# Expert phase: two weight slabs per half-width slot multiplied in plain fp32, one-pass scatter in those slots, paired-row layout for the down weights

A Trainium2 kernel in raw Bass, reviewed for correctness before it was run.

## The reference

~~~python
import math
import jax, jax.numpy as jnp
from jax import lax
import numpy as np
D_MODEL = 1024
BATCH = 1
SEQ = 256
DEPTH = 2
MEM_LEN = 256
EPS = 1e-6
SB_HEADS = 8
SB_HEAD_DIM = 64
SB_WIDTH = SB_HEADS * SB_HEAD_DIM
SB_BLOCK = 128
GLA_HEADS = 4
GLA_DK = 64
GLA_DV = 128
GLA_KW = GLA_HEADS * GLA_DK
GLA_VW = GLA_HEADS * GLA_DV
GLA_GATE_RANK = 16
GLA_GATE_TAU = 16.0
GLA_CHUNK = 64
CA_HEADS = 4
CA_HEAD_DIM = 128
CA_WIDTH = CA_HEADS * CA_HEAD_DIM
N_BRANCH = 3
IN_SPLITS = (SB_WIDTH, SB_WIDTH, SB_WIDTH, GLA_KW, GLA_KW, GLA_VW, GLA_GATE_RANK, GLA_VW, CA_WIDTH, N_BRANCH * D_MODEL)
IN_WIDTH = 3 * SB_WIDTH + 2 * GLA_KW + 2 * GLA_VW + GLA_GATE_RANK + CA_WIDTH + N_BRANCH * D_MODEL
D_FF = 2816
N_EXPERTS = 8
TOP_K = 2
D_FF_EXPERT = 3584
N_DENSE = (DEPTH + 1) // 2
N_MOE = DEPTH // 2
kernel_name = 'hybrid_sb_gla_memxattn_moe_trunk'
def rms_norm(x, g):
    xf = x.astype(jnp.float32)
    y = xf * lax.rsqrt(jnp.mean(xf * xf, axis=-1, keepdims=True) + EPS)
    return (y * g.astype(jnp.float32)).astype(x.dtype)
def split_heads(t, n):
    b, s, w = t.shape
    return t.reshape(b, s, n, w // n).transpose(0, 2, 1, 3)
def merge_heads(t):
    b, h, s, d = t.shape
    return t.transpose(0, 2, 1, 3).reshape(b, s, h * d)
def stick_breaking_attention(q, k, v):
    s_len, d = q.shape[2], q.shape[3]
    scale = d ** -0.5
    outs = []
    for i in range(s_len // SB_BLOCK):
        q0 = i * SB_BLOCK
        q1 = q0 + SB_BLOCK
        qb = q[:, :, q0:q1].astype(jnp.float32)
        kb = k[:, :, :q1].astype(jnp.float32)
        z = jnp.einsum('bhtd,bhsd->bhts', qb, kb) * scale
        causal = jnp.arange(q1)[None, :] < jnp.arange(q0, q1)[:, None]
        log_beta = jax.nn.log_sigmoid(z)
        log_1m_beta = jnp.where(causal, log_beta - z, 0.0)
        tail = lax.cumsum(log_1m_beta, axis=3, reverse=True) - log_1m_beta
        w = jnp.where(causal, jnp.exp(log_beta + tail), 0.0)
        outs.append(jnp.einsum('bhts,bhsd->bhtd', w.astype(v.dtype), v[:, :, :q1]))
    return jnp.concatenate(outs, axis=2)
def gla_chunked(q, k, v, log_a):
    b_, h_, s_len, dk = q.shape
    dv = v.shape[-1]
    c = GLA_CHUNK
    n = s_len // c
    qf = q.astype(jnp.float32).reshape(b_, h_, n, c, dk) * (dk ** -0.5)
    kf = k.astype(jnp.float32).reshape(b_, h_, n, c, dk)
    vf = v.astype(jnp.float32).reshape(b_, h_, n, c, dv)
    cum = jnp.cumsum(log_a.astype(jnp.float32).reshape(b_, h_, n, c, dk), axis=3)
    cum_last = cum[:, :, :, -1:, :]
    q_dec = qf * jnp.exp(cum)
    k_inv = kf * jnp.exp(-cum)
    k_end = kf * jnp.exp(cum_last - cum)
    tri = jnp.tril(jnp.ones((c, c), dtype=bool))
    scores = jnp.where(tri, jnp.einsum('bhnid,bhnjd->bhnij', q_dec, k_inv), 0.0)
    o_intra = jnp.einsum('bhnij,bhnjv->bhniv', scores, vf)
    kv_chunk = jnp.einsum('bhnjd,bhnjv->bhndv', k_end, vf)
    decay_chunk = jnp.exp(cum_last[:, :, :, 0, :])
    def step(state, inp):
        dec, kv = inp
        return dec[..., None] * state + kv, state
    _, states = lax.scan(step, jnp.zeros((b_, h_, dk, dv), jnp.float32),
                         (jnp.moveaxis(decay_chunk, 2, 0), jnp.moveaxis(kv_chunk, 2, 0)))
    states = jnp.moveaxis(states, 0, 2)
    o_inter = jnp.einsum('bhnid,bhndv->bhniv', q_dec, states)
    return (o_intra + o_inter).reshape(b_, h_, s_len, dv).astype(v.dtype)
def memory_cross_attention(q, mk, mv):
    d = q.shape[-1]
    s = jnp.einsum('bhtd,bhmd->bhtm', q.astype(jnp.float32), mk.astype(jnp.float32)) * (d ** -0.5)
    p = jax.nn.softmax(s, axis=-1)
    return jnp.einsum('bhtm,bhmd->bhtd', p.astype(mv.dtype), mv)
def hybrid_mixer(x, mem, norm_g, w_in, sb_q_g, sb_k_g, gla_a_up, gla_a_b, gla_o_g, ca_q_g, ca_k_g,
                 mem_norm_g, w_mem_kv, w_br_sb, w_br_gla, w_br_ca, w_out):
    b_, s_len, dm = x.shape
    h = rms_norm(x, norm_g)
    proj = h @ w_in
    offsets = np.cumsum(IN_SPLITS)[:-1].tolist()
    sb_q, sb_k, sb_v, g_q, g_k, g_v, g_a, g_r, ca_q, gates = jnp.split(proj, offsets, axis=-1)
    q_a = rms_norm(split_heads(sb_q, SB_HEADS), sb_q_g)
    k_a = rms_norm(split_heads(sb_k, SB_HEADS), sb_k_g)
    o_a = merge_heads(stick_breaking_attention(q_a, k_a, split_heads(sb_v, SB_HEADS)))
    log_a = jax.nn.log_sigmoid((g_a @ gla_a_up + gla_a_b).astype(jnp.float32)) / GLA_GATE_TAU
    o_b = gla_chunked(split_heads(g_q, GLA_HEADS), split_heads(g_k, GLA_HEADS),
                      split_heads(g_v, GLA_HEADS), split_heads(log_a, GLA_HEADS))
    o_b = merge_heads(rms_norm(o_b, gla_o_g)) * jax.nn.silu(g_r)
    mkv = rms_norm(mem, mem_norm_g) @ w_mem_kv
    m_k, m_v = jnp.split(mkv, 2, axis=-1)
    q_c = rms_norm(split_heads(ca_q, CA_HEADS), ca_q_g)
    k_c = rms_norm(split_heads(m_k, CA_HEADS), ca_k_g)
    o_c = merge_heads(memory_cross_attention(q_c, k_c, split_heads(m_v, CA_HEADS)))
    g = jax.nn.sigmoid(gates.astype(jnp.float32)).astype(x.dtype).reshape(b_, s_len, N_BRANCH, dm)
    merged = g[:, :, 0] * (o_a @ w_br_sb) + g[:, :, 1] * (o_b @ w_br_gla) + g[:, :, 2] * (o_c @ w_br_ca)
    return merged @ w_out
def swiglu(h, w_gate_up, w_down):
    gt, up = jnp.split(h @ w_gate_up, 2, axis=-1)
    return (jax.nn.silu(gt) * up) @ w_down
def moe_swiglu(h, w_router, w_gate_up, w_down):
    b_, s_len, dm = h.shape
    t = h.reshape(-1, dm)
    logits = (t @ w_router).astype(jnp.float32)
    top_val, top_idx = lax.top_k(logits, TOP_K)
    top_w = jax.nn.softmax(top_val, axis=-1)
    combine = jnp.sum(jax.nn.one_hot(top_idx, N_EXPERTS, dtype=jnp.float32) * top_w[..., None], axis=1)
    combine = combine.astype(t.dtype)
    y = jnp.zeros_like(t)
    for e in range(N_EXPERTS):
        y = y + combine[:, e:e + 1] * swiglu(t, w_gate_up[e], w_down[e])
    return y.reshape(b_, s_len, dm)
def setup_inputs(seed: int = 0) -> dict:
    key = jax.random.key(seed)
    ks = jax.random.split(key, 24)
    f32 = jnp.float32
    L = DEPTH
    def nrm(k, shape, fan_in):
        return jax.random.normal(k, shape, f32) * (fan_in ** -0.5)
    def gain(k, shape):
        return 1.0 + 0.1 * jax.random.normal(k, shape, f32)
    return {
        'x': jax.random.normal(ks[0], (BATCH, SEQ, D_MODEL), f32),
        'mem': jax.random.normal(ks[1], (BATCH, MEM_LEN, D_MODEL), f32),
        'mix_norm_g': gain(ks[2], (L, D_MODEL)),
        'w_in': nrm(ks[3], (L, D_MODEL, IN_WIDTH), D_MODEL),
        'sb_q_g': gain(ks[4], (L, SB_HEAD_DIM)),
        'sb_k_g': gain(ks[5], (L, SB_HEAD_DIM)),
        'gla_a_up': nrm(ks[6], (L, GLA_GATE_RANK, GLA_KW), GLA_GATE_RANK),
        'gla_a_b': 0.1 * jax.random.normal(ks[7], (L, GLA_KW), f32),
        'gla_o_g': gain(ks[8], (L, GLA_DV)),
        'ca_q_g': gain(ks[9], (L, CA_HEAD_DIM)),
        'ca_k_g': gain(ks[10], (L, CA_HEAD_DIM)),
        'mem_norm_g': gain(ks[11], (L, D_MODEL)),
        'w_mem_kv': nrm(ks[12], (L, D_MODEL, 2 * CA_WIDTH), D_MODEL),
        'w_br_sb': nrm(ks[13], (L, SB_WIDTH, D_MODEL), SB_WIDTH),
        'w_br_gla': nrm(ks[14], (L, GLA_VW, D_MODEL), GLA_VW),
        'w_br_ca': nrm(ks[15], (L, CA_WIDTH, D_MODEL), CA_WIDTH),
        'w_out': nrm(ks[16], (L, D_MODEL, D_MODEL), D_MODEL),
        'ffn_norm_g': gain(ks[17], (L, D_MODEL)),
        'ff_w_gate_up': nrm(ks[18], (N_DENSE, D_MODEL, 2 * D_FF), D_MODEL),
        'ff_w_down': nrm(ks[19], (N_DENSE, D_FF, D_MODEL), D_FF),
        'moe_w_router': nrm(ks[20], (N_MOE, D_MODEL, N_EXPERTS), D_MODEL),
        'moe_w_gate_up': nrm(ks[21], (N_MOE, N_EXPERTS, D_MODEL, 2 * D_FF_EXPERT), D_MODEL),
        'moe_w_down': nrm(ks[22], (N_MOE, N_EXPERTS, D_FF_EXPERT, D_MODEL), D_FF_EXPERT),
    }
def reference(x, mem, mix_norm_g, w_in, sb_q_g, sb_k_g, gla_a_up, gla_a_b, gla_o_g, ca_q_g, ca_k_g,
              mem_norm_g, w_mem_kv, w_br_sb, w_br_gla, w_br_ca, w_out, ffn_norm_g,
              ff_w_gate_up, ff_w_down, moe_w_router, moe_w_gate_up, moe_w_down):
    for layer in range(DEPTH):
        x = x + hybrid_mixer(x, mem, mix_norm_g[layer], w_in[layer], sb_q_g[layer], sb_k_g[layer],
                             gla_a_up[layer], gla_a_b[layer], gla_o_g[layer], ca_q_g[layer], ca_k_g[layer],
                             mem_norm_g[layer], w_mem_kv[layer], w_br_sb[layer], w_br_gla[layer],
                             w_br_ca[layer], w_out[layer])
        h = rms_norm(x, ffn_norm_g[layer])
        j = layer // 2
        if layer % 2 == 0:
            x = x + swiglu(h, ff_w_gate_up[j], ff_w_down[j])
        else:
            x = x + moe_swiglu(h, moe_w_router[j], moe_w_gate_up[j], moe_w_down[j])
    return x
_drawn_inputs = setup_inputs
def setup_inputs(seed=0):
    import zlib
    import numpy as np
    out = dict(_drawn_inputs(seed))
    spreads = {}
    factors = {'ca_q_g': 2.844}
    for name, (base, spread) in spreads.items():
        noise = np.random.default_rng([zlib.crc32(name.encode()), seed]).standard_normal(out[name].shape)
        drawn = base * np.exp(spread * noise) if base else spread * noise
        out[name] = __import__('jax').numpy.asarray(drawn.astype(out[name].dtype))
    for name, factor in factors.items():
        out[name] = (out[name] * factor).astype(out[name].dtype)
    return out
~~~

## The kernel before

This version passed the check below.

Parts that the change does not touch are left out, as marked.

~~~python
from contextlib import ExitStack
import concourse.bass as bass
from concourse import mybir
F32 = mybir.dt.float32
F32R = mybir.dt.float32r
I32 = mybir.dt.int32
U32 = mybir.dt.uint32
ALU = mybir.AluOpType
ACT = mybir.ActivationFunctionType
AX = mybir.AxisListType
P = 128
SEQ, DM, MEM = 256, 1024, 256
NT = SEQ // P
KT = DM // P
LAYERS = 2
EPS = 1e-6
BW = 512
SB_HEADS, SB_DH = 8, 64
GLA_HEADS, GLA_DK, GLA_DV, GLA_CHUNK, GATE_RANK, GATE_TAU = 4, 64, 128, 64, 16, 16.0
CA_HEADS, CA_DH = 4, 128
BRANCHES = 3
D_FF, EXPERTS, D_EXP = 2816, 8, 3584
C_SBQ, C_SBK, C_SBV, C_GQK, C_GV = 0, BW, 2 * BW, 3 * BW, 4 * BW
C_GA = C_GV + GLA_HEADS * GLA_DV
C_GR = C_GA + GATE_RANK
C_CAQ = C_GR + GLA_HEADS * GLA_DV
C_GATE = C_CAQ + CA_HEADS * CA_DH
SLAB = 1024
RAW, SPLIT = 5, 5
AHEAD = SPLIT - 1
CA_DELAY = 6
GROUP = 4
EXP_SLAB = 2048
EXP_RAW, EXP_RING, LATE = 14, 6, 1
FF_BLOCKS = [(c, min(BW, D_FF - c)) for c in range(0, D_FF, BW)]
FF_PARTS = [FF_BLOCKS[:3], FF_BLOCKS[3:]]
FF_KT = 3 * BW // P
STEP = [(c, min(DM, D_EXP - c)) for c in range(0, D_EXP, DM)]
STEPS = len(STEP)
GU = [KT * w // EXP_SLAB for _, w in STEP]
DN = [w // P * DM // EXP_SLAB for _, w in STEP]
EXP_SLABS = sum(2 * a + b for a, b in zip(GU, DN))
HT = DM // P
HT_END = STEP[-1][1] // P
assert EXP_SLABS % EXP_RAW == 0
UNSPLIT = ()
def ring_plan(few):
    plan, holders = [], [n - EXP_RING for n in range(EXP_RING)]
    for j in range(EXP_SLABS):
        if few and j in UNSPLIT:
            plan.append(None)
            continue
        place = sum(x is not None for x in plan) % EXP_RING
        plan.append((place, holders[place]))
        holders[place] = j
    assert holders == [EXP_SLABS - EXP_RING + n for n in range(EXP_RING)]
    return plan
RINGS = {few: ring_plan(few) for few in (False, True)}
def column(n):
    return slice(n, n + 1) if type(n) is int else bass.ds(n, 1)
def is_first(i):
    return type(i) is int and i == 0
def counted(few, j):
    return 2 if j + 1 < EXP_SLABS and RINGS[few][j + 1] is None else 1
CAP, FEW = P, P // 2
FEW_SLOTS = 3
OVER = 3
SLOTS = EXPERTS + OVER
TURNS = 4
BIAS = 32
GAINS = 16 * LAYERS * 9
class Product:
    def __init__(self, name, layer, kind, lhs, slabs, width, banks, taker):
        self.name, self.layer, self.kind, self.lhs = name, layer, kind, lhs
        self.slabs, self.width, self.banks, self.taker = slabs, width, banks, taker
        n = len(slabs)
        if name.startswith("branch") or name == "out":
            sizes = [min(GROUP, n - i) for i in range(0, n, GROUP)]
        elif name == "ff_down":
            sizes = [GROUP] + [1] * (n - 2 * GROUP) + [GROUP]
        else:
# ... lines 82 to 86 left out
def product_table(w_in, w_mem_kv, w_br, w_out, ff_gu, ff_down):
# ... lines 88 to 97 left out
    turn = [0]
    def cols(name, layer, w, c, width, lhs, taker, pair=None):
        if pair is None:
            pair = turn[0] % 2
# ... lines 102 to 132 left out
def trunk(nc, x_in, mem_in, mix_norm_g, w_in, sb_q_g, sb_k_g, gla_a_up, gla_a_b, gla_o_g, ca_q_g,
# ... lines 134 to 138 left out
    PRE = len(flat)
# ... lines 140 to 142 left out
    with ExitStack() as ctx:
        def sb(name, shape, dt=F32):
            return ctx.enter_context(nc.sbuf_tensor(name, shape, dt))
        def sem(name):
            return ctx.enter_context(nc.semaphore(name))
# ... lines 148 to 165 left out
        with ExitStack() as trunk_only:
            def early(name, shape, dt=F32):
                return trunk_only.enter_context(nc.sbuf_tensor(name, shape, dt))
# ... lines 169 to 185 left out
            hn = early("hn", [P, NT, DM])
            xt0 = early("xt0", [P, 2, KT, SEQ], F32R)
            r1 = early("r1", [P, 8192], F32R)
            a_up = early("a_up", [BIAS + 1, LAYERS, GLA_HEADS * GLA_DK])
        with nc.sbuf_tensor("exp_raw_a", [P, 10, EXP_SLAB], F32) as exp_raw_a:
            pass
        exp_lo_a = sb("exp_lo_a", [P, 10, EXP_SLAB], F32R)
        hs = sb("hs", [P, DM])
        exp_hi = sb("exp_hi", [P, EXP_RING, EXP_SLAB], F32R)
        low_part = sb("low_part", [P, DM], F32R)
        with nc.sbuf_tensor("exp_raw_b", [P, 4, EXP_SLAB], F32) as exp_raw_b:
            pass
        exp_lo_b = sb("exp_lo_b", [P, 4, EXP_SLAB], F32R)
        xg = sb("xg", [P, 2, KT, P], F32R)
        with nc.sbuf_tensor("route_x", [P, NT, KT, P], F32) as route_x:
            pass
        hts = sb("hts", [P, 2, HT, P], F32R)
        with nc.sbuf_tensor("xg_tok", [P, DM], F32) as xg_tok:
            pass
        hts_end = sb("hts_end", [P, 2, HT_END, P], F32R)
        sel = sb("sel", [P, NT, P])
        selT = sb("selT", [P, SEQ], F32R)
        small = sb("small", [P, 1024])
        fold = sb("fold", [P, P], F32R)
        ysp = hts[:, :, :, :].rearrange("p s k c -> p s (k c)")
        xt1 = r1[:, 0:4096].rearrange("p (s k t) -> p s k t", s=2, k=KT)
        ot = [r1[:, 4096 + 2048 * i:6144 + 2048 * i].rearrange("p (s k t) -> p s k t", s=2, k=4)
              for i in range(2)]
        ht = r1[:, 0:2 * FF_KT * SEQ].rearrange("p (s k t) -> p s k t", s=2, k=FF_KT)
        def view(a, *dims):
# ... lines 216 to 218 left out
            v = scr[:, a:a + n]
            names = "abc"[:len(dims)]
            if len(dims) == 1:
                return v
# ... lines 223 to 242 left out
        E = EXPERTS
# ... lines 244 to 258 left out
        pa = ctx.enter_context(nc.psum_tensor("pa", [P, 4 * BW], F32))
        ps = ctx.enter_context(nc.psum_tensor("ps", [P, 4 * BW], F32))
# ... lines 261 to 307 left out
        W_RAW_SLOT, GATES_SLOT, XT_SLOT, HN_SLOT = 8, 10, 11, 13
        assert len(exp_slots) == EXP_RAW
        h_rows = nc.dram_tensor("h_rows", [SEQ, DM], F32)
# ... lines 311 to 315 left out
        def in_order(side_work, product, alone):
            waiting = []
            def side():
                while waiting:
# ... lines 320 to 322 left out
                    except StopIteration:
                        waiting.pop(0)
            def finish(name=None):
                while waiting and (name is None or any(n == name for n, _ in waiting)):
                    side()
            alone["start"]()
            for p in table:
# ... lines 330 to 344 left out
                for name, work in side_work(p):
                    waiting.insert(0 if name == "head" else len(waiting), (name, work))
            finish()
        first_gate = [p for p in table if p.name == "ff_gate"][0]
# ... lines 349 to 352 left out
        NORMED = ("mem_k", "sb_q", "sb_k", "ca_q")
# ... lines 354 to 384 left out
        LEFT, RIGHT = slice(0, BW), slice(BW, DM)
        LEFT_K, RIGHT_K = slice(0, KT // 2), slice(KT // 2, KT)
# ... lines 387 to 407 left out
        def _(sp):
            for t in range(NT):
                sp.dma_start(hn[:, t, :], memory_in[:, t, :]).then_inc(first_tile[t], 16)
            for s, src in enumerate(flat):
                if s == 2:
                    sp.dma_start(xs[:, :, :], tokens).then_inc(x_loaded, 16)
                if s == 8 * RAW:
                    sp.dma_start(route_w[:, :, :], moe_router[0].rearrange("(k p) n -> p k n", p=P))\
                        .then_inc(route_loaded, 16)
                if s >= RAW:
                    sp.wait_ge(lo_ready, s - RAW + 1)
                dst = raw_slot(s)[:, 0:sizes[s]]
                if len(src.shape) == 3:
                    dst = dst.rearrange("p (k n) -> p k n", k=src.shape[1])
                sp.dma_start(dst, src).then_inc(raw_ready[s % RAW], 16)
            def expert_slabs(e, i):
                gate_up = moe_gate_up[0].rearrange("e (k p) n -> e p k n", p=P)
                down = moe_down[0].rearrange("e (k p) n -> e p k n", p=P)
                j = 0
                def load(src, n):
                    nonlocal j
                    if not is_first(i) or j >= EXP_RAW:
                        sp.wait_ge(slab_used, i * EXP_SLABS + (PRE + j - EXP_RAW + 1))
                    if j == W_RAW_SLOT:
                        sp.wait_ge(lo_ready, PRE)
                    if j == GATES_SLOT:
                        sp.wait_ge(norm_done, NT * (3 * LAYERS))
                    if j == XT_SLOT:
                        sp.wait_ge(slab_used, PRE)
                    if j == HN_SLOT:
                        sp.wait_ge(gathered, 2)
                        sp.wait_ge(h_stored, 16)
                    dst = exp_slots[j % EXP_RAW].rearrange("p (k n) -> p k n", k=n)
                    sp.dma_start(dst, src).then_inc(more_ready[j % EXP_RAW], 16)
                    j += 1
                def cols(c, w):
                    n = EXP_SLAB // w
                    for k in range(0, KT, n):
                        load(gate_up[bass.ds(e, 1), :, k:k + n, c:c + w]
                             .rearrange("e p k n -> p (e k) n"), n)
                def rows(s):
                    c, w = STEP[s]
                    n = EXP_SLAB // DM
                    for k in range(c // P, (c + w) // P, n):
                        load(down[bass.ds(e, 1), :, k:k + n, :].rearrange("e p k n -> p (e k) n"),
                             n)
                for s, (c, w) in enumerate(STEP):
                    cols(c, w)
                    cols(D_EXP + c, w)
                    if s > 0:
                        rows(s - 1)
                rows(STEPS - 1)
            sp.wait_ge(merge_step, NT * BRANCHES * LAYERS)
            expert_slabs(0, 0)
            sp.wait_ge(r_table, 1)
            slots = sp.value_load(slot_i[0:1, 0:1], min_val=EXPERTS, max_val=SLOTS)
            with sp.Fori(1, slots) as i:
                e = sp.value_load(slot_i[0:1, bass.ds(i + 1, 1)], min_val=0, max_val=EXPERTS - 1)
                expert_slabs(e, i)
            for t in range(NT):
# ... lines 468 to 665 left out
        def _(act):
# ... lines 667 to 695 left out
            def turned(dst, banks, t):
# ... lines 697 to 699 left out
                act.activation(dst[:, 0, :, t * P:(t + 1) * P],
                               banks[:, t * DM:(t + 1) * DM].rearrange("p (k t) -> p k t", k=KT),
                               ACT.Copy).then_inc(turn_hi, 1)
            def start():
                for t in range(NT):
# ... lines 705 to 737 left out
            def edge(p, at):
# ... lines 739 to 745 left out
                elif last_out(p) and at == "tile1":
                    route_left(0, 1)
            def bank(p, t):
                b = min(p.banks)
                return pa[:, (b + t) * BW:(b + t) * BW + p.width]
# ... lines 751 to 799 left out
            def sb_work(l):
                for c in range(SB_HEADS // 2):
# ... lines 802 to 816 left out
                    visit()
                    act.activation(ot[0][:, 0, c, :], ps[:, 0:SEQ], ACT.Copy).then_inc(sb_hi, 1)
                    yield
            def gla_work(l):
# ... lines 821 to 858 left out
                for t in range(NT):
                    act.activation(ot[1][:, 0, :, t * P:(t + 1) * P],
                                   ps[:, t * BW:(t + 1) * BW].rearrange("p (h t) -> p h t", h=4),
                                   ACT.Copy, scale=head_gains[:, l, 2:3]).then_inc(gla_hi, 1)
                yield
            def ca_work(l):
# ... lines 865 to 879 left out
                act.activation(pT[:, 0, :, :].rearrange("p h t -> p (h t)"), ps[:, 0:2 * BW],
                               ACT.Copy).then_inc(ca_pt, 1)
                yield
                yield
                visit()
                act.activation(ot[0][:, 0, :, :].rearrange("p h t -> p (h t)"), ps[:, 0:2 * BW],
                               ACT.Copy).then_inc(ca_hi, 1)
                yield
            blocks = 0
            def ff_work(width, k0):
# ... lines 890 to 893 left out
                for t in range(NT):
                    act.activation(ht[:, 0, k0:k0 + n, t * P:(t + 1) * P],
                                   ps[:, t * BW:t * BW + width].rearrange("p (k t) -> p k t", k=n),
                                   ACT.Copy).then_inc(ff_hi, 1)
                yield
            def side_work(p):
                l = p.layer
                for name in side_names(p):
                    yield name, (head_work() if name == "head" else sb_work(l) if name == "sb"
                                 else gla_work(l) if name == "gla" else ca_work(l) if name == "ca"
                                 else ff_work(p.width, hidden_tile(p)))
            in_order(side_work, product, {"start": start, "memory": memory, "x_norm": x_norm,
                                          "x_turn": x_turn, "ffn_tokens": ffn_norm})
            act.preload_act_table_set("exp_and_others")
            j = 0
            def expert_split(i, few, used, at_most=EXP_SLABS):
                nonlocal j
                while j < at_most:
                    if RINGS[few][j] is not None:
                        place, holder = RINGS[few][j]
                        if holder >= used - LATE:
                            return
                        act.wait_ge(more_ready[j % EXP_RAW], i * (16 * EXP_SLABS // EXP_RAW)
                                    + 16 * (j // EXP_RAW + 1))
                        act.wait_ge(slab_used, i * EXP_SLABS + (PRE + holder + 1))
                        act.activation(exp_hi[:, place, :], exp_slots[j % EXP_RAW], ACT.Copy)\
                            .then_inc(hi_ready, counted(few, j))
                    j += 1
            act.wait_ge(slab_used, PRE)
            expert_split(0, False, 0, 1)
            act.wait_ge(taken["rows"], residual("out", LAYERS - 1, 1))
            square(xs, 1)
            route_left(1, 2)
            expert_split(0, False, 0, 4)
            for c, half in enumerate((LEFT_K, RIGHT_K)):
                act.wait_ge(gathered, c + 1)
                act.activation(xg[:, 0, half, :], ps[:, DM + c * BW:DM + (c + 1) * BW]
                               .rearrange("p (k c) -> p k c", c=P), ACT.Copy).then_inc(xg_hi, 1)
            expert_split(0, False, 0)
            act.wait_ge(r_gap, 1)
            act.activation(wd, wd, ACT.Exp).then_inc(r_wd, 1)
            act.preload_act_table_set("silu_and_others")
            def tokens_hi(n, few):
                act.wait_ge(gathered, n + 1)
                w = FEW if few else P
                act.activation(xg[:, 0, :, 0:w],
                               ps[:, DM:2 * DM].rearrange("p (k c) -> p k c", k=KT)[:, :, 0:w],
                               ACT.Copy).then_inc(xg_hi, 1)
            def expert(i, few, next_few, folds=0):
                nonlocal j
# ... lines 944 to 950 left out
                def low(s, up):
                    w = STEP[s][1]
                    act.wait_ge(slab_used, at + (PRE + used))
                    act.wait_ge(low_folded, folds + (2 * s + up))
                    act.activation(low_part[:, 0:w], pa[:, up * DM:up * DM + w], ACT.Copy)\
                        .then_inc(low_ready, 1)
                def silu(s):
# ... lines 958 to 960 left out
                    else:
                        act.wait_ge(slab_used, at + (PRE + used))
                    act.activation(hs[:, 0:w], pa[:, 0:w], ACT.Silu).then_inc(e_silu, 1)
                def hidden_hi(s):
                    act.wait_ge(e_turned, i * STEPS + (s + 1))
                    dst, src = (hts, ps[:, DM:2 * DM]) if s < STEPS - 1 else \
                        (hts_end, pa[:, BW:2 * BW])
                    w = FEW if few else P
                    act.activation(dst[:, 0, :, 0:w],
                                   src.rearrange("p (k c) -> p k c", c=P)[:, :, 0:w], ACT.Copy)\
                        .then_inc(e_hi, 1)
                def choice_hi():
                    act.wait_ge(selt_turned, i + 1)
                    act.activation(selT[:, :], ps[:, DM:DM + SEQ], ACT.Copy).then_inc(selt_ready, 1)
                if not is_first(i):
                    expert_split(i, few, 0)
                    act.wait_ge(slab_used, at + PRE)
                    act.activation(ysp[:, 0, :], ps[:, 0:DM], ACT.Copy).then_inc(y_hi, 1)
                for s in range(STEPS):
                    half = GU[s] // 2
                    uses(GU[s])
                    if few:
                        low(s, 0)
                        if s > 1:
                            hidden_hi(s - 1)
                        uses(half)
                        if s == 1:
                            hidden_hi(s - 1)
                        silu(s)
                        uses(half)
# ... lines 991 to 1019 left out
            with act.Fori(7, slots) as i:
                expert(i, False, False)
            act.wait_ge(slab_used, slots * EXP_SLABS + PRE)
            for c in range(0, DM, BW):
                act.activation(ysp[:, 0, c:c + BW], ps[:, c:c + BW], ACT.Copy).then_inc(y_hi, 1)
        @block.vector
        def _(dve):
# ... lines 1027 to 1033 left out
            def splits_until(n):
                nonlocal done
                while done < min(n, PRE):
                    s, w = done, sizes[done]
                    dve.wait_ge(hi_ready, s + 1)
                    dve.tensor_tensor(w_lo[:, s % SPLIT, 0:w], raw_slot(s)[:, 0:w],
                                      w_hi[:, s % SPLIT, 0:w].bitcast(F32), ALU.subtract)\
                        .then_inc(lo_ready, 1)
                    done += 1
            visits = 0
# ... lines 1044 to 1232 left out
            def sb_work(l):
                for c in range(SB_HEADS // 2):
# ... lines 1235 to 1244 left out
                    visit()
                    dve.tensor_scalar(sb_w, z, 0.0, None, ALU.min).then_inc(sb_min, 1)
                    dve.wait_ge(sb_min, k + 1)
                    dve.sem_inc(side_free, 1)
# ... lines 1249 to 1397 left out
            strongest(1)
            link(dve.tensor_copy(topi, topu[:, :, :]))
            dve.wait_ge(r_const, 1)
            both = [P, 2, NT, E]
            link(dve.tensor_tensor(picks, iota_e.unsqueeze(1).unsqueeze(1).broadcast_to(both),
                                   topi[:, :, 0:2].rearrange("p t c -> p c t").unsqueeze(3)
                                   .broadcast_to(both), ALU.is_equal))
            dve.tensor_tensor(assign, pick1, pick2, ALU.add).then_inc(r_assign, 1)
            j = 0
            def expert_split(i, few, used, at_most=EXP_SLABS):
                nonlocal j
                while j < at_most:
                    if RINGS[few][j] is not None:
                        place, holder = RINGS[few][j]
                        if holder >= used - LATE:
                            return
                        dve.wait_ge(hi_ready, i * EXP_SLABS + (PRE + j + 1))
                        dve.tensor_tensor(exp_lo[j % EXP_RAW], exp_slots[j % EXP_RAW],
                                          exp_hi[:, place, :].bitcast(F32), ALU.subtract)\
                            .then_inc(lo_ready, counted(few, j))
                    j += 1
            dve.wait_ge(route_pos, 1)
            link(dve.scalar_tensor_tensor(out=pos, in0=pa[:, BW:BW + NT * E]
                                          .rearrange("p (t e) -> p t e", t=NT), scalar=1.0,
                                          in1=assign, op0=ALU.add, op1=ALU.mult))
            for t in range(NT):
                dve.tensor_scalar(sel[:, t, :], iota_c[:, :], pos[:, t, 0:1], None,
                                  ALU.is_equal).then_inc(sel_ready, 1)
            dve.wait_ge(route_count, 1)
            link(dve.tensor_copy(count, pa[:, 3 * BW:3 * BW + E]))
            expert_split(0, False, 0, 1)
            for c, half in enumerate((LEFT_K, RIGHT_K)):
                dve.wait_ge(xg_hi, c + 1)
                dve.tensor_tensor(xg[:, 1, half, :], ps[:, DM + c * BW:DM + (c + 1) * BW]
                                  .rearrange("p (k c) -> p k c", c=P),
                                  xg[:, 0, half, :].bitcast(F32), ALU.subtract).then_inc(xg_lo, 1)
            expert_split(0, False, 0, 2)
            link(dve.memset(slot_pos, 0.0))
# ... lines 1436 to 1438 left out
            def tokens_lo(n, few):
# ... lines 1440 to 1442 left out
                dve.tensor_tensor(dst,
                                  ps[:, DM:2 * DM].rearrange("p (k c) -> p k c", k=KT)[:, :, 0:w],
                                  xg[:, 0, :, 0:w].bitcast(F32), ALU.subtract).then_inc(xg_lo, 1)
            def slot_tables():
                dve.sem_inc(added, NT)
# ... lines 1448 to 1505 left out
            tables = slot_tables()
            def output_lo(n):
                dve.wait_ge(y_hi, n)
                dve.tensor_tensor(ysp[:, 1, :], ps[:, 0:DM], ysp[:, 0, :].bitcast(F32),
                                  ALU.subtract).then_inc(y_lo, 1)
            def add_slot(i):
                for t in range(NT):
                    dve.wait_ge(scattered, i * NT + (t + 1))
                    q = (1 - t) * DM
                    dve.scalar_tensor_tensor(out=xs[:, t, :], in0=ps[:, q:q + DM],
# ... lines 1516 to 1518 left out
            def expert(i, few, next_few, folds=0):
# ... lines 1520 to 1529 left out
                def hidden(s):
# ... lines 1531 to 1533 left out
                    else:
                        dve.wait_ge(slab_used, at + (PRE + used))
                    dve.wait_ge(e_silu, i * STEPS + (s + 1))
                    dve.tensor_tensor(hs[:, 0:w], pa[:, DM:DM + w], hs[:, 0:w], ALU.mult)\
                        .then_inc(e_h, 1)
                def hidden_lo(s):
                    dve.wait_ge(e_hi, i * STEPS + (s + 1))
                    dst, src = (hts, ps[:, DM:2 * DM]) if s < STEPS - 1 else \
                        (hts_end, pa[:, BW:2 * BW])
                    w = FEW if few else P
                    lo = dst[:, 0, :, FEW:P] if few else dst[:, 1, :, :]
                    dve.tensor_tensor(lo, src.rearrange("p (k c) -> p k c", c=P)[:, :, 0:w],
                                      dst[:, 0, :, 0:w].bitcast(F32), ALU.subtract)\
                        .then_inc(e_lo, 1)
                def choose_next():
                    dve.wait_ge(selt_turned, i + 1)
                    for t in range(NT):
                        dve.tensor_scalar(sel[:, t, :], (iota_few if next_few else iota_c)[:, :],
                                          slot_pos[:, t, column(i + 1)], None,
                                          ALU.is_equal).then_inc(sel_ready, 1)
                def name_tokens():
                    dve.wait_ge(token_found, i + 1)
                    dve.tensor_copy(token_of[:, :], ps[:, DM:DM + 1]).then_inc(token_ready, 1)
                if not is_first(i):
                    expert_split(i, few, 0)
                    output_lo(i)
                for s in range(STEPS):
                    half = GU[s] // 2
                    if few and s == 1:
                        uses(half)
                        hidden(0)
                        choose_next()
                        uses(half)
                        uses(half)
                        hidden_lo(0)
                        uses(half)
                        uses(DN[0])
                        name_tokens()
# ... lines 1572 to 1574 left out
                    if s > 0:
                        hidden_lo(s - 1)
                    elif not is_first(i):
                        add_slot(i)
                    uses(GU[s])
# ... lines 1580 to 1614 left out
            for c in range(2):
                cols = slice(c * BW, (c + 1) * BW)
                dve.wait_ge(y_hi, slots + c)
                dve.tensor_tensor(ysp[:, 1, cols], ps[:, cols], ysp[:, 0, cols].bitcast(F32),
                                  ALU.subtract).then_inc(y_lo, 1)
            add_slot(slots)
        @block.tensor
        def _(pe):
# ... lines 1623 to 1677 left out
            def merged_turn(l, t):
                pe.wait_ge(merge_step, NT * (BRANCHES * (l + 1) - 1) + t + 1)
                turn_tokens(False, ps, t)
            def passes(dst, hi, lo, m_hi, m_lo, first, last):
                pe.matmul(dst, hi, m_hi, start=first, stop=False)
                pe.matmul(dst, hi, m_lo, start=False, stop=False)
                return pe.matmul(dst, lo, m_hi, start=False, stop=last)
            def product(p, side, finish):
                if p.name.startswith("branch"):
                    pe.wait_ge(branch_lo, BRANCHES * p.layer + int(p.name[-1]) + 1)
                lhs = lhs_of[p.lhs]
                b = min(p.banks)
# ... lines 1690 to 1705 left out
                def multiply(n, tiles):
                    s = p.first + n
                    pe.wait_ge(lo_ready, s + 1)
                    if p.width < P:
                        for k in range(KT):
# ... lines 1711 to 1762 left out
            def head_work():
# ... lines 1764 to 1774 left out
                yield
            def mm(dst, a, b, start, stop):
                return pe.matmul(dst, a, b, start=start, stop=stop, skip_group_check=True)
            def sb_work(l):
                for c in range(SB_HEADS // 2):
                    k = 4 * l + c
                    if c == 0:
                        pe.wait_ge(consts, 2)
                        pe.wait_ge(gains_loaded, GAINS)
                        pe.wait_ge(head_done, len(NORMED) * l + 3)
                        pe.wait_ge(taken["act"], nth_of("sb_v", l))
                    enter()
# ... lines 1787 to 1892 left out
            def ca_work(l):
                yield from pause(CA_DELAY)
                enter()
                pe.wait_ge(head_done, len(NORMED) * (l + 1))
                for t in range(NT):
                    for h in range(CA_HEADS):
# ... lines 1899 to 1946 left out
            route_scores(0)
            route_turn(1, (0, KT // 2), 3)
            route_turn(1, (KT // 2, KT), 4)
            route_scores(1)
            pe.wait_ge(r_assign, 1)
            mm(pa[:, BW:BW + NT * E], utri[:, :], assign.rearrange("p t e -> p (t e)"), True, False)
            mm(pa[:, BW + E:BW + 2 * E], ones[:, :], assign[:, 0, :], False, True)\
                .then_inc(route_pos, 1)
            mm(pa[:, 3 * BW:3 * BW + E], ones[:, :], assign[:, 0, :], True, False)
            mm(pa[:, 3 * BW:3 * BW + E], ones[:, :], assign[:, 1, :], False, True)\
                .then_inc(route_count, 1)
            def find_tokens(n):
                pe.wait_ge(sel_ready, (n + 1) * NT)
                for t in range(NT):
                    ins = mm(ps[:, DM:DM + 2], sel[:, t, :], token_no[:, t, :], t == 0, t == NT - 1)
                ins.then_inc(token_found, 1)
            def scatter(n, halves=1):
                pe.wait_ge(selt_ready, n)
                pe.wait_ge(y_lo, n + (halves - 1))
                for t in range(NT):
                    for c in range(2):
                        for h in range(2):
                            dst = (1 - t) * DM + c * BW
                            ins = mm(ps[:, dst:dst + BW], selT[:, t * P:(t + 1) * P],
                                     ysp[:, h, c * BW:(c + 1) * BW], h == 0, h == 1)
                    ins.then_inc(scattered, 1)
            pe.wait_ge(sel_ready, NT)
            for k in range(KT):
                for t in range(NT):
                    ins = mm(ps[:, DM + k * P:DM + (k + 1) * P], hn[:, t, k * P:(k + 1) * P],
                             sel[:, t, :], k % 4 == 0 and t == 0, t == NT - 1)
                if k % 4 == 3:
                    ins.then_inc(gathered, 1)
            def expert(i, few, folds=0):
                at = i * EXP_SLABS
                j = 0
                def terms(dst, src, k, cols, first, last):
                    m_hi, m_lo = exp_hi[:, RINGS[few][j][0], cols], exp_lo[j % EXP_RAW][:, cols]
                    if not few:
                        return passes(dst, src[:, 0, k, :], src[:, 1, k, :], m_hi, m_lo, first, last)
                    pe.matmul(dst, src[:, 0, k, :], m_hi, start=first, stop=False)
                    return pe.matmul(dst, src[:, 0, k, :], m_lo, start=False, stop=last)
                def block(bank, s, part):
                    nonlocal j
                    w = STEP[s][1]
                    n = EXP_SLAB // w
                    for q in part:
                        pe.wait_ge(lo_ready, at + (PRE + j + 1))
                        for kk in range(n):
                            k = q * n + kk
                            for c in range(0, w, BW):
                                ins = terms(pa[:, bank * DM + c:bank * DM + c + BW], xg, k,
                                            slice(kk * w + c, kk * w + c + BW), k == 0, k == KT - 1)
                        ins.then_inc(slab_used, 1)
                        j += 1
                def fold_low(s, up):
                    pe.wait_ge(low_ready, folds + (2 * s + up + 1))
                    for c in range(0, STEP[s][1], BW):
                        ins = mm(pa[:, up * DM + c:up * DM + c + BW], fold[:, :],
                                 low_part[:, c:c + BW], False, True)
                    ins.then_inc(low_folded, 1)
                def turn_hidden(s):
                    pe.wait_ge(e_h, i * STEPS + (s + 1))
                    dst = ps[:, DM:2 * DM] if s < STEPS - 1 else pa[:, BW:2 * BW]
                    for a in range(STEP[s][1] // P):
                        ins = pe.transpose(dst[:, a * P:(a + 1) * P], hs[:, a * P:(a + 1) * P],
                                           ident[:, :])
                    ins.then_inc(e_turned, 1)
                def turn_choice():
                    if not is_first(i):
                        pe.wait_ge(added, i * NT + NT)
                    for t in range(NT):
                        ins = pe.transpose(ps[:, DM + t * P:DM + (t + 1) * P], sel[:, t, :],
                                           ident[:, :])
                    ins.then_inc(selt_turned, 1)
                def turn_tokens_of_next():
                    pe.wait_ge(token_loaded, i * 16 + 16)
                    for k in range(KT):
                        ins = pe.transpose(ps[:, DM + k * P:DM + (k + 1) * P],
                                           xg_tok[:, k * P:(k + 1) * P], ident[:, :])
                    ins.then_inc(gathered, 1)
                def down(s, part):
                    nonlocal j
                    src = hts if s < STEPS - 1 else hts_end
                    pe.wait_ge(e_lo, i * STEPS + (s + 1))
                    n = EXP_SLAB // DM
                    for q in part:
                        pe.wait_ge(lo_ready, at + (PRE + j + 1))
                        for kk in range(n):
                            k = q * n + kk
                            for c in range(0, DM, BW):
                                ins = terms(ps[:, c:c + BW], src, k,
                                            slice(kk * DM + c, kk * DM + c + BW),
                                            s == 0 and k == 0, s == STEPS - 1 and k == HT_END - 1)
                        ins.then_inc(slab_used, 1)
                        j += 1
                pe.wait_ge(xg_hi, i + 2)
                pe.wait_ge(xg_lo, i + 2)
                for s in range(STEPS):
                    n = GU[s]
                    first, second = range(n // 2), range(n // 2, n)
                    if s > 0:
                        pe.wait_ge(e_silu, i * STEPS + s)
                    block(0, s, first)
                    if few and s == 1:
                        fold_low(0, 1)
                    block(0, s, second)
                    if s == 0 and not is_first(i):
                        scatter(i)
                    if s == 1:
                        pe.wait_ge(selt_ready, i + 1)
                    elif s == 2:
                        pe.wait_ge(token_ready, i + 1)
                    if s > (1 if few else 0):
                        turn_hidden(s - 1)
                    elif s == 1:
                        pe.wait_ge(e_h, i * STEPS + 1)
                    block(1, s, first)
                    if few:
                        fold_low(s, 0)
# ... lines 2067 to 2069 left out
                    if s == 0:
                        turn_choice()
                    elif s < STEPS - 1:
                        if s == 1 and not few:
                            pe.wait_ge(e_lo, i * STEPS + 1)
# ... lines 2075 to 2103 left out
_INS = ["x", "mem", "mix_norm_g", "w_in", "sb_q_g", "sb_k_g", "gla_a_up", "gla_a_b", "gla_o_g",
        "ca_q_g", "ca_k_g", "mem_norm_g", "w_mem_kv", "w_br_sb", "w_br_gla", "w_br_ca", "w_out",
        "ffn_norm_g", "ff_w_gate_up", "ff_w_down", "moe_w_router", "moe_w_gate_up", "moe_w_down"]
def kernel(**inputs):
# ... lines 2108 to 2112 left out
    for name in _INS:
        a = np.ascontiguousarray(inputs[name])
        arrays[f"in_{name}"] = a
        args.append(nc.dram_tensor(f"in_{name}", a.shape, mybir.dt.from_np(a.dtype),
                                   kind="ExternalInput").ap())
    out = nc.dram_tensor("out", [1, SEQ, DM], F32, kind="ExternalOutput").ap()
# ... lines 2119 to 2121 left out
~~~

## The change

In the slots with at most 64 tokens the stationary tile already holds high and low token parts side by side. Slabs 11 and 33 can therefore go to the tensor engine raw, in plain fp32 matmuls, with no split by ScalarE or VectorE; the ring of high parts gets a per-slot offset to follow the skipped places. The same slots scatter the preceding output from one fp32 copy, `y_whole`, instead of a high and a low half. The down weights are loaded with two consecutive rows per partition, so each partition reads one 8 KiB run, and the hidden transposes take every second column to match.

~~~diff
--- before.py
+++ after.py
@@ -42,27 +42,30 @@
 EXP_SLABS = sum(2 * a + b for a, b in zip(GU, DN))
 HT = DM // P
 HT_END = STEP[-1][1] // P
 assert EXP_SLABS % EXP_RAW == 0
-UNSPLIT = ()
-def ring_plan(few):
-    plan, holders = [], [n - EXP_RING for n in range(EXP_RING)]
+UNSPLIT = (11, 33)
+def ring_plan(few, offset):
+    plan, holders = [], [(n - offset) % EXP_RING - EXP_RING for n in range(EXP_RING)]
     for j in range(EXP_SLABS):
         if few and j in UNSPLIT:
             plan.append(None)
             continue
-        place = sum(x is not None for x in plan) % EXP_RING
+        place = (offset + sum(x is not None for x in plan)) % EXP_RING
         plan.append((place, holders[place]))
         holders[place] = j
-    assert holders == [EXP_SLABS - EXP_RING + n for n in range(EXP_RING)]
+    assert sorted(holders) == [EXP_SLABS - EXP_RING + n for n in range(EXP_RING)]
     return plan
-RINGS = {few: ring_plan(few) for few in (False, True)}
+def ring_of(i, few):
+    smaller = (i - 1) // 2 if type(i) is int and i > 0 else 0
+    return ring_plan(few, -smaller * len(UNSPLIT) % EXP_RING)
+assert 3 * len(UNSPLIT) % EXP_RING == 0 and EXP_SLABS % EXP_RING == 0
 def column(n):
     return slice(n, n + 1) if type(n) is int else bass.ds(n, 1)
 def is_first(i):
     return type(i) is int and i == 0
 def counted(few, j):
-    return 2 if j + 1 < EXP_SLABS and RINGS[few][j + 1] is None else 1
+    return 2 if few and j + 1 in UNSPLIT else 1
 CAP, FEW = P, P // 2
 FEW_SLOTS = 3
 OVER = 3
 SLOTS = EXPERTS + OVER
@@ -197,8 +200,10 @@
             pass
         exp_lo_b = sb("exp_lo_b", [P, 4, EXP_SLAB], F32R)
         xg = sb("xg", [P, 2, KT, P], F32R)
         with nc.sbuf_tensor("route_x", [P, NT, KT, P], F32) as route_x:
+            pass
+        with nc.sbuf_tensor("y_whole", [P, DM], F32) as y_whole:
             pass
         hts = sb("hts", [P, 2, HT, P], F32R)
         with nc.sbuf_tensor("xg_tok", [P, DM], F32) as xg_tok:
             pass
@@ -421,9 +426,9 @@
                     dst = dst.rearrange("p (k n) -> p k n", k=src.shape[1])
                 sp.dma_start(dst, src).then_inc(raw_ready[s % RAW], 16)
             def expert_slabs(e, i):
                 gate_up = moe_gate_up[0].rearrange("e (k p) n -> e p k n", p=P)
-                down = moe_down[0].rearrange("e (k p) n -> e p k n", p=P)
+                down = moe_down[0].rearrange("e (q p k) n -> e p q (k n)", p=P, k=EXP_SLAB // DM)
                 j = 0
                 def load(src, n):
                     nonlocal j
                     if not is_first(i) or j >= EXP_RAW:
@@ -446,12 +451,12 @@
                         load(gate_up[bass.ds(e, 1), :, k:k + n, c:c + w]
                              .rearrange("e p k n -> p (e k) n"), n)
                 def rows(s):
                     c, w = STEP[s]
-                    n = EXP_SLAB // DM
-                    for k in range(c // P, (c + w) // P, n):
-                        load(down[bass.ds(e, 1), :, k:k + n, :].rearrange("e p k n -> p (e k) n"),
-                             n)
+                    n = EXP_SLAB // DM * P
+                    for q in range(c // n, (c + w) // n):
+                        load(down[bass.ds(e, 1), :, q:q + 1, :].rearrange("e p q n -> p (e q) n"),
+                             1)
                 for s, (c, w) in enumerate(STEP):
                     cols(c, w)
                     cols(D_EXP + c, w)
                     if s > 0:
@@ -908,10 +913,10 @@
             j = 0
             def expert_split(i, few, used, at_most=EXP_SLABS):
                 nonlocal j
                 while j < at_most:
-                    if RINGS[few][j] is not None:
-                        place, holder = RINGS[few][j]
+                    if ring_of(i, few)[j] is not None:
+                        place, holder = ring_of(i, few)[j]
                         if holder >= used - LATE:
                             return
                         act.wait_ge(more_ready[j % EXP_RAW], i * (16 * EXP_SLABS // EXP_RAW)
                                     + 16 * (j // EXP_RAW + 1))
@@ -974,9 +979,10 @@
                     act.activation(selT[:, :], ps[:, DM:DM + SEQ], ACT.Copy).then_inc(selt_ready, 1)
                 if not is_first(i):
                     expert_split(i, few, 0)
                     act.wait_ge(slab_used, at + PRE)
-                    act.activation(ysp[:, 0, :], ps[:, 0:DM], ACT.Copy).then_inc(y_hi, 1)
+                    act.activation(y_whole[:, :] if few else ysp[:, 0, :], ps[:, 0:DM], ACT.Copy)\
+                        .then_inc(y_hi, 1)
                 for s in range(STEPS):
                     half = GU[s] // 2
                     uses(GU[s])
                     if few:
@@ -1406,10 +1412,10 @@
             j = 0
             def expert_split(i, few, used, at_most=EXP_SLABS):
                 nonlocal j
                 while j < at_most:
-                    if RINGS[few][j] is not None:
-                        place, holder = RINGS[few][j]
+                    if ring_of(i, few)[j] is not None:
+                        place, holder = ring_of(i, few)[j]
                         if holder >= used - LATE:
                             return
                         dve.wait_ge(hi_ready, i * EXP_SLABS + (PRE + j + 1))
                         dve.tensor_tensor(exp_lo[j % EXP_RAW], exp_slots[j % EXP_RAW],
@@ -1555,9 +1561,12 @@
                     dve.wait_ge(token_found, i + 1)
                     dve.tensor_copy(token_of[:, :], ps[:, DM:DM + 1]).then_inc(token_ready, 1)
                 if not is_first(i):
                     expert_split(i, few, 0)
-                    output_lo(i)
+                    if few:
+                        dve.sem_inc(y_lo, 1)
+                    else:
+                        output_lo(i)
                 for s in range(STEPS):
                     half = GU[s] // 2
                     if few and s == 1:
                         uses(half)
@@ -1959,8 +1968,17 @@
                 pe.wait_ge(sel_ready, (n + 1) * NT)
                 for t in range(NT):
                     ins = mm(ps[:, DM:DM + 2], sel[:, t, :], token_no[:, t, :], t == 0, t == NT - 1)
                 ins.then_inc(token_found, 1)
+            def scatter_whole(n):
+                pe.wait_ge(selt_ready, n)
+                pe.wait_ge(y_hi, n)
+                for t in range(NT):
+                    for c in range(2):
+                        dst = (1 - t) * DM + c * BW
+                        ins = mm(ps[:, dst:dst + BW], selT[:, t * P:(t + 1) * P].bitcast(F32),
+                                 y_whole[:, c * BW:(c + 1) * BW], True, True)
+                    ins.then_inc(scattered, 1)
             def scatter(n, halves=1):
                 pe.wait_ge(selt_ready, n)
                 pe.wait_ge(y_lo, n + (halves - 1))
                 for t in range(NT):
@@ -1978,11 +1996,12 @@
                 if k % 4 == 3:
                     ins.then_inc(gathered, 1)
             def expert(i, few, folds=0):
                 at = i * EXP_SLABS
+                ring = ring_of(i, few)
                 j = 0
                 def terms(dst, src, k, cols, first, last):
-                    m_hi, m_lo = exp_hi[:, RINGS[few][j][0], cols], exp_lo[j % EXP_RAW][:, cols]
+                    m_hi, m_lo = exp_hi[:, ring[j][0], cols], exp_lo[j % EXP_RAW][:, cols]
                     if not few:
                         return passes(dst, src[:, 0, k, :], src[:, 1, k, :], m_hi, m_lo, first, last)
                     pe.matmul(dst, src[:, 0, k, :], m_hi, start=first, stop=False)
                     return pe.matmul(dst, src[:, 0, k, :], m_lo, start=False, stop=last)
@@ -1990,27 +2009,38 @@
                     nonlocal j
                     w = STEP[s][1]
                     n = EXP_SLAB // w
                     for q in part:
-                        pe.wait_ge(lo_ready, at + (PRE + j + 1))
+                        if ring[j] is None:
+                            pe.wait_ge(more_ready[j % EXP_RAW], i * (16 * EXP_SLABS // EXP_RAW)
+                                       + 16 * (j // EXP_RAW + 1))
+                        else:
+                            pe.wait_ge(lo_ready, at + (PRE + j + 1))
                         for kk in range(n):
                             k = q * n + kk
                             for c in range(0, w, BW):
-                                ins = terms(pa[:, bank * DM + c:bank * DM + c + BW], xg, k,
-                                            slice(kk * w + c, kk * w + c + BW), k == 0, k == KT - 1)
+                                dst = pa[:, bank * DM + c:bank * DM + c + BW]
+                                cols = slice(kk * w + c, kk * w + c + BW)
+                                if ring[j] is None:
+                                    ins = pe.matmul(dst, xg[:, 0, k, :].bitcast(F32),
+                                                    exp_slots[j % EXP_RAW][:, cols],
+                                                    start=k == 0, stop=k == KT - 1)
+                                else:
+                                    ins = terms(dst, xg, k, cols, k == 0, k == KT - 1)
                         ins.then_inc(slab_used, 1)
                         j += 1
                 def fold_low(s, up):
                     pe.wait_ge(low_ready, folds + (2 * s + up + 1))
                     for c in range(0, STEP[s][1], BW):
                         ins = mm(pa[:, up * DM + c:up * DM + c + BW], fold[:, :],
                                  low_part[:, c:c + BW], False, True)
                     ins.then_inc(low_folded, 1)
+                row_pairs = hs[:, :].rearrange("p (q c k) -> p q k c", c=P, k=EXP_SLAB // DM)
                 def turn_hidden(s):
                     pe.wait_ge(e_h, i * STEPS + (s + 1))
                     dst = ps[:, DM:2 * DM] if s < STEPS - 1 else pa[:, BW:2 * BW]
                     for a in range(STEP[s][1] // P):
-                        ins = pe.transpose(dst[:, a * P:(a + 1) * P], hs[:, a * P:(a + 1) * P],
+                        ins = pe.transpose(dst[:, a * P:(a + 1) * P], row_pairs[:, a // 2, a % 2, :],
                                            ident[:, :])
                     ins.then_inc(e_turned, 1)
                 def turn_choice():
                     if not is_first(i):
@@ -2050,9 +2080,11 @@
                     block(0, s, first)
                     if few and s == 1:
                         fold_low(0, 1)
                     block(0, s, second)
-                    if s == 0 and not is_first(i):
+                    if s == 0 and few:
+                        scatter_whole(i)
+                    elif s == 0 and not is_first(i):
                         scatter(i)
                     if s == 1:
                         pe.wait_ge(selt_ready, i + 1)
                     elif s == 2:
~~~

## The check

The check is the build for the chip, then a run in the instruction-level simulator with its race detector on. The run must end, and the outputs must be finite and agree with the reference within bounds. The ways it can end:

A. it passes
B. a data race: two accesses to the same memory (SBUF, PSUM or DRAM) that nothing orders, a PSUM bank conflict among them
C. a semaphore race: a wait that different increments can meet, or an increment or clear that is not ordered with a wait and can change what the wait sees
D. deadlock or hang: instructions wait on each other for ever, whether the build finds the cycle, the simulator stops, or the run times out
E. NaN or inf turns up in an output or on the way
F. wrong values: finite, but they differ from the reference by more than the check allows
G. a read of memory that was never written or still holds another tile's data, or an access out of bounds
H. the build refuses the kernel: no space, an operand or instruction that the hardware rules do not allow, or a check of the builder such as low-precision accumulation
I. the chip stops the program with an error

## The review, before the run

**Ring of high parts (riskiest).** There are 42 slabs: gate 0–3, up 4–7; then 8–11, 12–15, down 16–19; then 20–23, 24–27, 28–31; then 32–33, 34–35, 36–39, 40–41. Slabs 11 and 33 are both gate slabs, so only `block` meets `None`; `down` never does.

A small slot places 40 slabs, so the next slot's start moves by 40 mod 6 = 4, that is −2. A full slot moves it by 42 mod 6 = 0. `ring_of` gives offsets 0, 0, 4, 4, 2, 2 for i = 1..6 and 0 from 7 on. This fits small slots at 2, 4 and 6, which agrees with `FEW_SLOTS = 3` and `Fori(7, slots)`. The schedule itself is in lines not shown.

The initial holders `(n - offset) % EXP_RING - EXP_RING` put −6 at the first place used. The last six slabs, 36–41, are always split, so negative holders name the right slabs and the `sorted` assertion holds.

**Counts.** `counted` adds 2 at slabs 10 and 32 on both `hi_ready` and `lo_ready`. Slab 12 still waits for PRE+13, and each slot totals 42. No consumer waits on the value of a skipped slab.

**Raw slab read.** PE waits for `more_ready[j % EXP_RAW]` at `i*48 + 16*(j//14+1)`, the value ScalarE would use. SP reloads the slot only after `slab_used` for that slab, which PE raises on its last matmul. One DMA per slot semaphore is in flight, so the wait is unambiguous.

**Deadlock.** After the skip at 11, holders are j−7 for j = 12..17 and j−6 again for 18 to 32; after the skip at 33 they are j−7 for j = 34..39 and j−6 from 40. Both splitters stop at `holder >= used - LATE`, so the dependency at a given `used` is unchanged and slabs only become available sooner. Raw data at most about six ahead fits the 14 slots.

**Accumulation.** Slab 11 covers k = 6,7 and slab 33 covers k = 4..7. Both use `start=False` and stop at k = 7, in a group opened by the fp32r passes. Both operands are fp32: `xg[...].bitcast(F32)` and `exp_slots`, which VectorE already reads as fp32. Output is 512 columns, one bank.

**`y_whole`.** It shares the first 4 KiB of `hts`, the same bytes as `ysp[:, 0, :]`. ScalarE writes it after `slab_used` reaches `at + PRE`, when every earlier PE read of `hts` is done. PE reads after `y_hi >= n`. The next writer, `hidden_hi(0)`, waits for `e_turned`, which PE raises after the scatter.

**Dropping the `y_lo` wait.** The old wait also ordered VectorE before PE's PSUM writes. Banks 2–3: VectorE's reads are covered by `xg_lo >= i + 2`, `e_lo` and `token_ready`. Banks 0–1: the last `add_slot` read is covered by `added`, and VectorE no longer reads the output there. ScalarE's read is covered by `y_hi`.

**`y_lo` counts.** `dve.sem_inc(y_lo, 1)` keeps one increment per slot. It cannot satisfy the previous slot's wait early, since `add_slot` had VectorE wait for `scattered`, raised after that wait. `y_hi` still rises once per slot, and each rise follows the previous slot's scatter.

**Down layout.** Slab q, partition p, half kk holds row 256q + 2p + kk. The transpose for a = 2q + kk takes column 256q + 2c + kk through `row_pairs[:, a // 2, a % 2, :]`, and `down` uses k = 2q + kk. They agree. Row ranges 0–3, 4–7, 8–11 and 12–13 cover 3584/256 = 14 blocks. Source and destination are both [128, 1, 2048]. The last step reads only columns 0–511 of `hs`.

**Numerics.** Raw fp32 weights against the stored high and low rows lose nothing; `fold` still adds the halves.

**Least trust.** The per-slot ring offset, because it hard-codes the alternation of slots; next, the builder's acceptance of an increment of 2 on a compute instruction.

A 83%, B 3%, C 3%, D 3%, E 1%, F 3%, G 1%, H 2%, I 1%.
Forecast: A.

## The result

The version passed the check. It also gave the right result on a Trainium2 chip.

## Why

No ablation or earlier failing try is shown. The explanation rests on the code and on the two runs, simulator and chip, that came out right. The slips named below were not run.

**Places in the high-part ring.** A slot has 42 slabs, and a small slot splits 40 of them. With `UNSPLIT = (11, 33)` the place where the next slot starts moves by 40 mod 6 = 4. A full slot moves it by 42 mod 6 = 0.

With small slots at 2, 4 and 6, the starts are 0 for slots 1–2, 4 for 3–4, 2 for 5–6 and 0 from 7. `return ring_plan(few, -smaller * len(UNSPLIT) % EXP_RING)` gives exactly these. The loop `act.Fori(7, slots)` has a symbolic index, so it gets offset 0, and `assert 3 * len(UNSPLIT) % EXP_RING == 0 and EXP_SLABS % EXP_RING == 0` justifies that.

The holders must turn with the places. In slot 3 the first slab goes to place 4 with holder −6. In slot 2, slab 36 was the 35th split slab, index 34, and 34 mod 6 = 4. So the wait `act.wait_ge(slab_used, i * EXP_SLABS + (PRE + holder + 1))` names the slab that really sits there.

With offset 0 in slot 3, the first slab would go to place 0. That place holds slab 38, while the wait covers only slab 36, so ScalarE could overwrite a high part not yet multiplied. The `sorted(holders)` assertion would not notice.

**Counts over the skipped slabs.** `return 2 if few and j + 1 in UNSPLIT else 1` makes slabs 10 and 32 count twice on `hi_ready` and `lo_ready`. Slab 12 still waits for PRE+13, and the slot ends at 42. An increment of 1 would leave the later counts short, so that slab 12's wait, and each one after it, could be met only by a later slab's increment; the shortfall would grow by two with each small slot.

**The raw read.** For slab 11 PE waits on `more_ready` at `i*48 + 16`, and for slab 33 at `i*48 + 48`. Neither splitter touches those two slabs. SP reloads a slot only after the `slab_used` count raised by its last matmul, so one load per slot semaphore is in flight and the wait has one meaning.

The fp32 matmuls continue an open group with `start=k == 0, stop=k == KT - 1`. Slab 11 covers k = 6 and 7, slab 33 covers k = 4 to 7, so neither restarts the sum.

**`y_whole`.** It lies on the first 4 KiB of `hts`. ScalarE writes it after `act.wait_ge(slab_used, at + PRE)`, when all earlier down products have been issued and finished. PE reads it after `pe.wait_ge(y_hi, n)`. That wait also orders ScalarE's read of `ps[:, 0:DM]` before the t = 1 scatter writes those banks.

VectorE no longer reads the output in these slots, so the dropped `y_lo` wait left nothing of its own unguarded there. `dve.sem_inc(y_lo, 1)` keeps the count for the next full slot. Without it, PE in that slot would wait for a value one too high.

**Down layout.** Load, transpose and product agree. Slab q, partition p, half kk is row 256q + 2p + kk. The transpose with a = 2q + kk takes column 256q + 2c + kk. `down` uses k = 2q + kk in every slot, full or small. Changing only the load would have paired weights with the wrong hidden columns: finite, wrong values.

**Not settled.** The schedule of small slots and part of the `uses` bookkeeping are in lines left out. The placement at 2, 4 and 6 is inferred from `FEW_SLOTS = 3`, `Fori(7, slots)` and the formula. Nothing printed shows whether the change saved time.

## On a chip

The PSUM page of the Trainium skill says that colliding reads can be wrong near the edge of the overlap window even without an error. Here the chip run gave the right result. That rests on the stated result; how often it was run is not shown.

## The review in hindsight

The forecast was right. The deciding step was the ring count: "A small slot places 40 slabs, so the next slot's start moves by 40 mod 6 = 4", compared slot by slot with what `ring_of` returns. The holders were then checked as well as the places, which matters because the `sorted` assertion accepts a wrong offset.

The second deciding step was asking what else the dropped `y_lo` wait had ordered, and finding another wait for each bank pair. The layout was closed by writing one row formula for load, transpose and product.

One step was thinner than the rest. The review gave the negative holders in words and worked no place of a later slot through, such as place 4 in slot 3 against slab 36. That number would have closed the place it trusted least. The review said openly that the small-slot schedule was not visible.

## What to carry to other kernels

When some items skip a ring, recompute for each later pass both the place and the earlier holder its wait names; an assertion on the set of holders does not check where each one sits. When a wait is dropped, list every access it ordered, not only the data it was named for, and find another wait for each. When an item skips a counted stage, check on every semaphore of that stage that another increment (a neighbour's, or a bare `sem_inc`) or a shifted wait value makes up for it. When a load layout changes, write one index formula and test it against every operand that must match.
